# Rescheduling the last merged columns, the convolution pads and the first output block's Strassen-style sums across the output-projection chunks

A Trainium2 kernel in raw Bass, reviewed for correctness before it was run.

## The reference

~~~python
import jax, jax.numpy as jnp
from jax import lax
import numpy as np
D_MODEL = 2048
BATCH = 1
SEQ = 256
DEPTH = 1
HEAD_DIM = 128
N_SB_HEADS = 8
N_DSA_HEADS = 8
N_IDX_HEADS = 16
IDX_DIM = 64
ROPE_THETA = 500000.0
ROPE_DIM = HEAD_DIM // 4
IDX_ROPE_DIM = IDX_DIM // 4
MAX_TOPK = 256
D_FF = 5632
CONV_WIDTH = 3
Q_BLOCK = 128
EPS = 1e-6
SB_W = N_SB_HEADS * HEAD_DIM
DSA_W = N_DSA_HEADS * HEAD_DIM
IDX_QW = N_IDX_HEADS * IDX_DIM
IN_SPLITS = (SB_W, SB_W, SB_W, DSA_W, DSA_W, DSA_W, IDX_QW, IDX_DIM, N_IDX_HEADS, D_MODEL, D_MODEL)
IN_COLS = sum(IN_SPLITS)
IN_OFFSETS = tuple(int(v) for v in np.cumsum(IN_SPLITS)[:-1])
kernel_name = "hybrid_stickbreak_dsa_convffn"
def rms_norm(x, g):
    xf = x.astype(jnp.float32)
    y = xf * lax.rsqrt(jnp.mean(xf * xf, axis=-1, keepdims=True) + EPS)
    return (y * g.astype(jnp.float32)).astype(x.dtype)
def partial_rope(x, positions, rot_dim):
    half = rot_dim // 2
    freqs = ROPE_THETA ** (-jnp.arange(0, rot_dim, 2, dtype=jnp.float32) / rot_dim)
    ang = positions.astype(jnp.float32)[..., None] * freqs
    cos = jnp.cos(ang)[:, :, None, :].astype(x.dtype)
    sin = jnp.sin(ang)[:, :, None, :].astype(x.dtype)
    x1, x2, rest = x[..., :half], x[..., half:rot_dim], x[..., rot_dim:]
    return jnp.concatenate([x1 * cos - x2 * sin, x1 * sin + x2 * cos, rest], axis=-1)
def to_blocks(a):
    b, s = a.shape[:2]
    return a.reshape(b, s // Q_BLOCK, Q_BLOCK, *a.shape[2:]).swapaxes(0, 1)
def from_blocks(a):
    nb, b, qb = a.shape[:3]
    return a.swapaxes(0, 1).reshape(b, nb * qb, *a.shape[3:])
def stick_breaking_attention(q, k, v):
    S = q.shape[1]
    scale = HEAD_DIM ** -0.5
    key_pos = jnp.arange(S)
    starts = jnp.arange(S // Q_BLOCK, dtype=jnp.int32) * Q_BLOCK
    def block(args):
        qb, start = args
        z = jnp.einsum('bqhd,bshd->bhqs', qb, k).astype(jnp.float32) * scale
        t = start + jnp.arange(Q_BLOCK)
        mask = key_pos[None, :] < t[:, None]
        log_beta = jax.nn.log_sigmoid(z)
        log_1mb = jnp.where(mask, jax.nn.log_sigmoid(-z), 0.0)
        suffix = lax.cumsum(log_1mb, axis=3, reverse=True) - log_1mb
        a = jnp.where(mask, jnp.exp(log_beta + suffix), 0.0)
        return jnp.einsum('bhqs,bshd->bqhd', a.astype(v.dtype), v)
    out = lax.map(block, (to_blocks(q), starts))
    return from_blocks(out)
def indexed_sparse_attention(q, k, v, iq, ik, iw, topk):
    B, S = q.shape[:2]
    scale = HEAD_DIM ** -0.5
    idx_scale = IDX_DIM ** -0.5 * N_IDX_HEADS ** -0.5
    key_pos = jnp.arange(S)
    bidx = jnp.arange(B)[:, None, None]
    starts = jnp.arange(S // Q_BLOCK, dtype=jnp.int32) * Q_BLOCK
    def block(args):
        qb, iqb, iwb, start = args
        t = start + jnp.arange(Q_BLOCK)
        sc = jnp.einsum('bqhd,bsd->bqhs', iqb, ik).astype(jnp.float32)
        score = jnp.einsum('bqhs,bqh->bqs', jax.nn.relu(sc), iwb.astype(jnp.float32) * idx_scale)
        causal = key_pos[None, :] <= t[:, None]
        score = jnp.where(causal[None], score, -jnp.inf)
        _, sel = lax.top_k(score, topk)
        valid = sel <= t[None, :, None]
        k_sel = k[bidx, sel]
        v_sel = v[bidx, sel]
        logits = jnp.einsum('bqhd,bqkhd->bhqk', qb, k_sel).astype(jnp.float32) * scale
        logits = jnp.where(valid[:, None], logits, -jnp.inf)
        p = jax.nn.softmax(logits, axis=-1)
        return jnp.einsum('bhqk,bqkhd->bqhd', p.astype(v.dtype), v_sel)
    out = lax.map(block, (to_blocks(q), to_blocks(iq), to_blocks(iw), starts))
    return from_blocks(out)
def causal_depthwise_conv(u, w, b):
    C = u.shape[-1]
    y = lax.conv_general_dilated(u, w[:, None, :].astype(u.dtype), window_strides=(1,),
                                 padding=[(CONV_WIDTH - 1, 0)],
                                 dimension_numbers=('NWC', 'WIO', 'NWC'),
                                 feature_group_count=C)
    return y + b
def setup_inputs(seed: int = 0) -> dict:
    key = jax.random.key(seed)
    ks = jax.random.split(key, 13)
    f32 = jnp.float32
    x = jax.random.normal(ks[0], (BATCH, SEQ, D_MODEL), f32)
    positions = jnp.broadcast_to(jnp.arange(SEQ, dtype=jnp.int32), (BATCH, SEQ))
    attn_norm_g = 1.0 + 0.02 * jax.random.normal(ks[1], (D_MODEL,), f32)
    w_in = jax.random.normal(ks[2], (D_MODEL, IN_COLS), f32) * D_MODEL ** -0.5
    q_norm_g = 1.0 + 0.02 * jax.random.normal(ks[3], (HEAD_DIM,), f32)
    k_norm_g = 1.0 + 0.02 * jax.random.normal(ks[4], (HEAD_DIM,), f32)
    w_branch = jax.random.normal(ks[5], (SB_W + DSA_W, D_MODEL), f32) * SB_W ** -0.5
    w_out = jax.random.normal(ks[6], (D_MODEL, D_MODEL), f32) * D_MODEL ** -0.5
    ffn_norm_g = 1.0 + 0.02 * jax.random.normal(ks[7], (D_MODEL,), f32)
    w_up = jax.random.normal(ks[8], (D_MODEL, 2 * D_FF), f32) * D_MODEL ** -0.5
    conv_w = jax.random.normal(ks[9], (CONV_WIDTH, 2 * D_FF), f32) * CONV_WIDTH ** -0.5
    conv_b = 0.01 * jax.random.normal(ks[10], (2 * D_FF,), f32)
    w_down = jax.random.normal(ks[11], (D_FF, D_MODEL), f32) * D_FF ** -0.5
    return {"x": x, "positions": positions, "attn_norm_g": attn_norm_g, "w_in": w_in,
            "q_norm_g": q_norm_g, "k_norm_g": k_norm_g, "w_branch": w_branch, "w_out": w_out,
            "ffn_norm_g": ffn_norm_g, "w_up": w_up, "conv_w": conv_w, "conv_b": conv_b,
            "w_down": w_down}
def reference(x, positions, attn_norm_g, w_in, q_norm_g, k_norm_g, w_branch, w_out,
              ffn_norm_g, w_up, conv_w, conv_b, w_down):
    B, S, _ = x.shape
    topk = min(MAX_TOPK, S // 4)
    for _layer in range(DEPTH):
        h = rms_norm(x, attn_norm_g)
        proj = h @ w_in
        (q_sb, k_sb, v_sb, q_ds, k_ds, v_ds, q_ix, k_ix, w_ix, g_sb, g_ds) = jnp.split(proj, IN_OFFSETS, axis=-1)
        heads = lambda a, n, d: a.reshape(B, S, n, d)
        o_sb = stick_breaking_attention(heads(q_sb, N_SB_HEADS, HEAD_DIM),
                                        heads(k_sb, N_SB_HEADS, HEAD_DIM),
                                        heads(v_sb, N_SB_HEADS, HEAD_DIM)).reshape(B, S, SB_W)
        qd = partial_rope(rms_norm(heads(q_ds, N_DSA_HEADS, HEAD_DIM), q_norm_g), positions, ROPE_DIM)
        kd = partial_rope(rms_norm(heads(k_ds, N_DSA_HEADS, HEAD_DIM), k_norm_g), positions, ROPE_DIM)
        vd = heads(v_ds, N_DSA_HEADS, HEAD_DIM)
        iq = partial_rope(heads(q_ix, N_IDX_HEADS, IDX_DIM), positions, IDX_ROPE_DIM)
        ik = partial_rope(k_ix[:, :, None, :], positions, IDX_ROPE_DIM)[:, :, 0, :]
        o_ds = indexed_sparse_attention(qd, kd, vd, iq, ik, w_ix, topk).reshape(B, S, DSA_W)
        merged = (jax.nn.sigmoid(g_sb) * (o_sb @ w_branch[:SB_W])
                  + jax.nn.sigmoid(g_ds) * (o_ds @ w_branch[SB_W:]))
        x = x + merged @ w_out
        h = rms_norm(x, ffn_norm_g)
        u = causal_depthwise_conv(h @ w_up, conv_w, conv_b)
        gate, val = jnp.split(u, 2, axis=-1)
        x = x + (jax.nn.silu(gate) * val) @ w_down
    return x
_drawn_inputs = setup_inputs
def setup_inputs(seed=0):
    import zlib
    import numpy as np
    out = dict(_drawn_inputs(seed))
    spreads = {}
    factors = {'attn_norm_g': 3.152, 'q_norm_g': 8.0, 'k_norm_g': 8.0, 'ffn_norm_g': 3.947, 'conv_b': 8.0}
    for name, (base, spread) in spreads.items():
        noise = np.random.default_rng([zlib.crc32(name.encode()), seed]).standard_normal(out[name].shape)
        drawn = base * np.exp(spread * noise) if base else spread * noise
        out[name] = __import__('jax').numpy.asarray(drawn.astype(out[name].dtype))
    for name, factor in factors.items():
        out[name] = (out[name] * factor).astype(out[name].dtype)
    return out
~~~

## The kernel before

This version passed the check below.

Parts that the change does not touch are left out, as marked.

~~~python
import math
from collections import namedtuple
import numpy as np
import concourse.bass as bass
from concourse import mybir
from contextlib import ExitStack
def hybrid_layer(nc, x, positions, attn_norm_g, w_in, q_norm_g, k_norm_g, w_branch, w_out,
                 ffn_norm_g, w_up, conv_w, conv_b, w_down, out):
    f32 = mybir.dt.float32
    f32r = mybir.dt.float32r
    i32 = mybir.dt.int32
    ACT = mybir.ActivationFunctionType
    ALU = mybir.AluOpType
    AX = mybir.AxisListType
    ds = bass.ds
    P = 128
    S, D = x.shape[1], x.shape[2]
    TH = S // P
    KT = D // P
    HD = 128
    NH = 8
    NI, ID = 16, 64
    FF = w_down.shape[0]
    FT = FF // P
    TOPK = min(256, S // 4)
    EPS = 1e-6
    SCALE = HD ** -0.5
    IDX_SCALE = ID ** -0.5 * NI ** -0.5
    HALF = HD // 4 // 2
    IHALF = ID // 4 // 2
    GRP = 512
    CK = 2
    CPG = KT // CK
    BLOCK = 2 * GRP
    SLOTS = 4
    AHEAD = 3
    NB = 5
    TAIL_AT = 7 * BLOCK
    TAIL = ID + NI
    TAIL_CK = 4
    GATE_AT = TAIL_AT + TAIL
    KEYS = P + S
    C_ROWS = KT // TAIL_CK
    Step = namedtuple("Step", "m pair made chunk raw")
    S_BLOCKS = range(2, NB)
    S_PAIRS = KT // 2 // 2
    ROWS_AT = [C_ROWS, C_ROWS + 2 * CPG]
    for b in S_BLOCKS:
        ROWS_AT.append(ROWS_AT[-1] + 2 * CPG + (2 * S_PAIRS if b > 2 else 0))
    C_HEADS = ROWS_AT[-1] + 2 * CPG + 2 * S_PAIRS
    ROWS_AT.append(C_HEADS)
    C_GATES = C_HEADS + 4 * CPG
    C_BRANCH = C_GATES + 8 * CPG
    C_OUT = C_BRANCH + 4 * CPG
    OUT_SUMMED = 3
    OUT_AT = [C_OUT + (2 * CPG + 2 * OUT_SUMMED) * m for m in range(3)]
    C_UP = OUT_AT[2]
    OUT_BLOCKS = range(NB, NB + 2)
    BLOCK_END = {**{b: ROWS_AT[b + 1] for b in S_BLOCKS}, NB: OUT_AT[1], NB + 1: OUT_AT[2]}
# ... lines 60 to 69 left out
    def turns(*pairs):
        return [("summed" if i % 2 == 0 else "plain", p) for i, p in enumerate(pairs)]
    ROW_ORDER = turns(0, 4, 1, 5, 2, 6, 3, 7)
    OUT_ORDER = [[("plain", 4)] + turns(0, 5, 1, 6, 2, 3) + [("plain", 7)],
                 turns(0, 4, 1, 5, 2, 6) + [("plain", 3), ("plain", 7)]]
    ROW_STEPS = block_steps({b: ROW_ORDER for b in S_BLOCKS}, ROWS_AT[2], 0)
    ROW_RAWS = 2 * len(ROW_STEPS)
    OUT_STEPS = block_steps({b: OUT_ORDER[b - NB] for b in OUT_BLOCKS}, C_OUT, ROW_RAWS)
    OUT_RAWS = 2 * len(OUT_STEPS)
    PART = {s.chunk + k: (s, k) for s in ROW_STEPS + OUT_STEPS
            for k in range(2 if s.made is None else 4)}
    ROW_S = [s for s in ROW_STEPS + OUT_STEPS if s.made is not None]
    OUT_FIRST = OUT_STEPS[1]
    FAR_LAST = {b: [s for s in ROW_S if s.m == b][-1].chunk for b in BLOCK_END}
    ROW_LOADS = ROW_RAWS // (SLOTS + 2)
    ROW_SAVED = (C_HEADS - ROWS_AT[2]) // SLOTS - ROW_LOADS
    OUT_EXTRA = (OUT_RAWS - 2 * SLOTS) // (SLOTS + 2)
    OUT_SAVED = (C_UP - C_OUT) // SLOTS - OUT_EXTRA - 2
    ROW_SLOT = [(q + SLOTS) % (SLOTS + 2) for q in range(ROW_RAWS)]
# ... lines 89 to 94 left out
    ROW_TURN = [first_turn(q)
                + ROW_SLOT[ROW_RAWS if q >= ROW_RAWS else 0:q + 1].count(ROW_SLOT[q])
                for q in range(ROW_RAWS + OUT_RAWS)]
    ROW_BEFORE = [max([o for o in range(ROW_RAWS if q >= ROW_RAWS else 0, q)
                       if ROW_SLOT[o] == ROW_SLOT[q]], default=None)
                  for q in range(ROW_RAWS + OUT_RAWS)]
    INDEX_AT = (-3, 1, 5, 9)
    ROW_JOINS = 8 * len(S_BLOCKS)
    S_COPIES = 4 * len(BLOCK_END)
    S_BATCHES = 2 * S_PAIRS // 2
    NU = FF // GRP
    C_DOWN = C_UP + NU * 2 * CPG
    PAIRS = FT // 2
    Batch = namedtuple("Batch", "pair count whole_at diff_at rest_at hi_at lo_at")
    BATCHES = [Batch(8, 2, (1, 1), (2, 0), (2, 1), (3, 1), (4, 0)),
# ... lines 110 to 113 left out
    SUMMED = [b.pair + j for b in BATCHES for j in range(b.count)]
    def down_steps():
# ... lines 116 to 124 left out
        table, chunk = [], C_DOWN
        for i, (m, pair, made) in enumerate(first + second):
            table.append(Step(m, pair, made, chunk, 2 * i))
            chunk += 2 if made is None else 4
        assert all(sorted(s.pair for s in table if s.m == m) == [*range(PAIRS)] for m in range(2))
        return table, chunk
    STEPS, C_END = down_steps()
    WIDE_FROM = 20
    RAW_SLOT = [q % SLOTS if q < WIDE_FROM else (q - WIDE_FROM) % (SLOTS + 2)
                for q in range(2 * len(STEPS))]
    RAW_TURN = [(C_DOWN // SLOTS - ROW_SAVED - OUT_SAVED if RAW_SLOT[q] < SLOTS
                 else ROW_LOADS + OUT_EXTRA) + RAW_SLOT[:q + 1].count(RAW_SLOT[q])
                for q in range(2 * len(STEPS))]
    RAW_BEFORE = [max([o for o in range(q) if RAW_SLOT[o] == RAW_SLOT[q]], default=None)
                  for q in range(2 * len(STEPS))]
    S_LIST = [s for s in STEPS if s.made is not None]
    S_COUNT = {s: i for i, s in enumerate(S_LIST)}
    S_LAST = [[s for s in S_LIST if s.m == m][-1] for m in range(2)]
    P_END = [STEPS[PAIRS].chunk, C_END]
    ORDER = [["11p1", "12v5", "22v5", "u2", "u3", "11p2", "12v3", "21q4", "22e8", "12u2", "21u3",
# ... lines 145 to 147 left out
    def summed(m, name):
        return len(ORDER[0]) * m + ORDER[m].index(name) + 1
    for first in (C_ROWS, C_HEADS, C_GATES, C_BRANCH, C_OUT, C_UP, C_DOWN):
        assert first % SLOTS == 0
    NONCAUSAL, TAKEN, MASKED = -1e38, -3e38, -1e30
    ROUND = 1.5 * 2.0 ** 23
    TWO_PI_A, TWO_PI_B = 6.28125, 0.00193500518798828125
    TWO_PI_C = 2 * math.pi - TWO_PI_A - TWO_PI_B
    SIN_MAX = 3.1415925
    FREQS = [float(np.float32(500000.0) ** np.float32(-i / HALF)) for i in range(HALF)]
    ctx = ExitStack()
    with ctx:
        KB = 1024
        ARENA = 206 * KB
        arena = ctx.enter_context(nc.sbuf_tensor("arena", [P, ARENA // 4], f32))
# ... lines 163 to 166 left out
        def sem(name):
            return ctx.enter_context(nc.semaphore(name))
        hT = at("hT", [KT, 2 * S], 0, f32r)
        mT = at("mT", [KT, 2 * S], 0, f32r)
        tok = at("tok", [NB, TH, BLOCK], 32 * KB)
        gates = at("gates", [2 * KT, S], 72 * KB)
        diag = at("diag", [TH, P], 72 * KB)
# ... lines 174 to 243 left out
        FAR_AT = {2: (86, 193, 195, 197), 3: (86, 193, 195, 197), 4: (88, 90, 92, 94),
                  5: (80, 82, 84, 86), 6: (80, 82, 84, 86)}
        far_out = {b: [at(f"far_out{b}{i}", [GRP], at_ * KB) for i, at_ in enumerate(FAR_AT[b])]
                   for b in BLOCK_END}
        near_out = [at(f"near_out{o}", [GRP], (32 + 2 * o) * KB) for o in range(4)]
# ... lines 249 to 286 left out
        banks = [ctx.enter_context(nc.psum_tensor(f"bank{i}", [P, 512], f32)) for i in range(8)]
        A, B = banks[:4], banks[4:]
        DIRECT, PARTIAL = (A, B), (B, A)
        NEAR = {2: B, 3: A, 4: B, 5: A, 6: B}
        FAR = {2: A, 3: B, 4: A, 5: B, 6: A}
        FAR_ORDER = (0, 1, 3, 2)
# ... lines 293 to 454 left out
        def _(sp):
# ... lines 456 to 472 left out
            for b in range(2):
                for g in range(2):
                    load_group(ROWS_AT[b] + g * CPG, w_in, 0,
                               2 * BLOCK + (NB - 1 - b) * BLOCK + g * GRP)
            def load_step(step, w, col):
                for k in range(2):
                    q = step.raw + k
                    slot, old = ROW_SLOT[q], ROW_BEFORE[q]
                    if old is not None:
                        was = (ROW_STEPS + OUT_STEPS)[old // 2]
                        wait_alone(sp, lo_done, was.chunk + old % 2 + 1)
                        if was.made is not None:
                            wait_alone(sp, (sum13_done, sum4_done)[old % 2],
                                       ROW_S.index(was) + 1)
                    elif slot < SLOTS:
                        wait_alone(sp, lo_done, (ROWS_AT[2], C_OUT)[stage(step)] - SLOTS + slot + 1)
# ... lines 489 to 493 left out
            for step in ROW_STEPS:
                load_step(step, w_in, (2 + NB - 1 - step.m) * BLOCK)
            with sp.Fori(0, 4) as g:
                load_group(C_HEADS, w_in, CPG * g, GRP * g)
# ... lines 498 to 501 left out
            for step in OUT_STEPS:
                load_step(step, w_out, (step.m - NB) * BLOCK)
            with sp.Fori(0, NU) as n:
                for b in range(2):
                    load_group(C_UP + b * CPG, w_up, 2 * CPG * n, b * FF + GRP * n)
            for i, step in enumerate(STEPS):
                for k in range(2):
                    q = step.raw + k
# ... lines 510 to 534 left out
        def _(act):
# ... lines 536 to 593 left out
            def chunk_hi(c):
# ... lines 595 to 602 left out
                elif k == 2:
                    src = ssum13[stage(step)]
                    act.wait_ge(sum13_done, ROW_S.index(step) + 1)
                else:
                    src = ssum24[stage(step)]
                    act.wait_ge(sum2_done, ROW_S.index(step) + 1)
                    act.wait_ge(sum4_done, ROW_S.index(step) + 1)
                width = GRP if step.made is not None and k == 0 else 2 * GRP
                act.wait_ge(w_used, c - SLOTS + 1)
# ... lines 612 to 643 left out
            def index_block(i):
                for p, first in enumerate(INDEX_AT):
                    if i == first + 1:
                        act.wait_ge(iqT_full, 1 + p + 1)
# ... lines 648 to 662 left out
            def group_out(b, g):
                for t in range(TH):
                    wait_full(act, tok_full, 2 * b + g, TH, t, ROWS_AT[b] + CPG * (g + 1))
                    act.activation(tok[:, NB - 1 - b, t, g * GRP:(g + 1) * GRP],
                                   A[2 * g + t][:, :], ACT.Copy,
                                   scale=rstd2[:, t:t + 1]).then_inc(tok_done, 1)
            def far_copy(b, i):
                act.activation(far_out[b][i][:, :], FAR[b][i][:, :], ACT.Copy).then_inc(far_copied, 1)
            def near_copy(b, o):
                t, h = o // 2, o % 2
                wait_full(act, down_full, b - 2, 4, o, BLOCK_END[b])
                if b == NB:
                    act.activation(near_out[o][:, :], NEAR[b][o][:, :], ACT.Copy)\
                        .then_inc(near_copied, 1)
                    return
                act.activation(tok[:, NB - 1 - b, t, h * GRP:(h + 1) * GRP], NEAR[b][o][:, :],
                               ACT.Copy, scale=rstd2[:, t:t + 1]).then_inc(tok_done, 1)
            def block_out(c):
                for b, end in BLOCK_END.items():
                    last = FAR_LAST[b]
                    if c == last + 4:
                        act.wait_ge(w_used, last + 1)
# ... lines 685 to 691 left out
                    if c == last + 7:
                        act.wait_ge(w_used, last + 4)
                        far_copy(b, 2)
                    if c == end + 2 and b != NB + 1:
                        near_copy(b, 0)
                        near_copy(b, 1)
                    if c == (end + 3 if b != NB - 1 else end + 2) and b != NB + 1:
                        near_copy(b, 2)
                        near_copy(b, 3)
# ... lines 701 to 735 left out
            def gates_body(h):
                for j in range(CPG):
# ... lines 738 to 747 left out
                    if j == 2:
                        act.wait_ge(ntop_done, h + 1)
                        for t, (k0, k1) in enumerate(((0, P), (P, KEYS))):
                            act.activation(prob[:, k0:k1], logit[:, k0:k1], ACT.Exp,
                                           bias=ntop[:, t:t + 1], scale=SCALE,
                                           accum_out=psum_e[:, t:t + 1]).then_inc(prob_raw, 1)
                    if j == 3:
                        act.wait_ge(stay_done, h + 1)
                        act.activation(stay_hi[:, :], stay[:, :], ACT.Copy)\
                            .then_inc(stay_hi_done, 1)
                    if j == 5:
                        act.wait_ge(suffix_full, h + 1)
                        act.activation(stick[:, :], B[0][:, 0:KEYS], ACT.Exp)\
                            .then_inc(stick_raw, 1)
                    if j == 6:
                        act.wait_ge(probT_full, h + 1)
                        act.activation(probT[:, :], B[3][:, 0:KEYS], ACT.Copy)\
                            .then_inc(probT_done, 1)
                column_halves(col_full, part_done, A, part, 4 + h, C_GATES + CPG + CPG * h)
                for full, done, bank, at_head in ((sb_full, sb_hi, B[2], h),
                                                  (ds_full, ds_hi, B[3], NH + h)):
                    act.wait_ge(full, 1 + h + 1)
                    act.activation(oT[:, ds(at_head, 1), 0:S], bank[:, 0:S].unsqueeze(1),
                                   ACT.Copy).then_inc(done, 1)
            act.activation(neg_tri_r[:, :], neg_tri[:, :], ACT.Copy).then_inc(neg_set, 1)
            act.activation(neg_one_r[:, :], neg_one[:, :], ACT.Copy).then_inc(neg_set, 1)
            with act.Fori(0, NH) as h:
                gates_body(h)
            def merged_hi(n, ct):
                act.wait_ge(mix_done, 4 * n + ct + 1)
                act.activation(mT[:, ds(4 * n + ct, 1), 0:S], br[0][ct][:, :].unsqueeze(1),
                               ACT.Copy).then_inc(mT_hi, 1)
            def branch_body(n, before):
                for j in range(CPG):
                    chunk_hi(C_BRANCH + AHEAD + CPG * n + j)
                    if before and j < 4:
                        merged_hi(n - 1, j)
                    if j in (4, 5):
                        for ct in (2 * j - 8, 2 * j - 7):
                            column_halves(col_full, part_done, A, part, 12 + n,
                                          C_BRANCH + CPG // 2 + CPG * n, [ct])
                    if j in (5, 6):
                        for ct in (2 * j - 10, 2 * j - 9):
                            act.activation(sig[0][ct][:, :].unsqueeze(1),
                                           gates[:, ds(4 * n + ct, 1), :],
                                           ACT.Sigmoid).then_inc(sig_done, 1)
                    if j in (6, 7):
                        for ct in (2 * j - 12, 2 * j - 11):
                            act.activation(sig[1][ct][:, :].unsqueeze(1),
                                           gates[:, ds(KT + 4 * n + ct, 1), :],
                                           ACT.Sigmoid).then_inc(sig_done, 1)
                    if n in (2, 3) and j == 0:
                        left_hi_part(n)
                column_halves(bcol_full, bpart_done, B, partb, n, C_BRANCH + CPG + CPG * n)
            act.wait_ge(col_scaled, 12)
            branch_body(0, False)
            for n in range(1, 4):
                branch_body(n, True)
            def square(n):
                m, h, t = n // 4, n // 2 % 2, n % 2
                act.wait_ge(row_joined, ROW_JOINS + 12 * (m + 1))
                act.wait_ge(ss_done, 2 * TH + n - 1)
                act.activation(junk2[:, t, :], y[:, t, ds(GRP * (2 * m + h), GRP)], ACT.Square,
                               accum_out=ss[:, t, 2 * m + h:2 * m + h + 1]).then_inc(ss_done, 1)
            for c in range(C_OUT + AHEAD, C_UP + AHEAD):
                i = c - AHEAD - C_OUT
                chunk_hi(c)
                if 3 <= i < 7:
                    merged_hi(3, i - 3)
                block_out(c)
                if 18 <= c - OUT_AT[1] < 22:
                    square(c - OUT_AT[1] - 18)
                if c == C_UP + 1:
                    transposed_hi(h2T, KT, 1, range(4), A)
            def gate_half(n, ct):
                wait_full(act, col_full, 16 + n, 4, ct, C_UP + CPG + 2 * CPG * n)
                act.activation(u[0][ct][:, 2:S + 2], A[ct][:, S:2 * S], ACT.Copy)\
                    .then_inc(part_done, 1)
            def val_half(n, ct):
                wait_full(act, bcol_full, 4 + n, 4, ct, C_UP + 2 * CPG + 2 * CPG * n)
                act.activation(u[1][ct][:, 2:S + 2], B[ct][:, S:2 * S], ACT.Copy)\
                    .then_inc(bpart_done, 1)
            def gate_silu(n, ct):
                e = 4 * n + ct
                act.wait_ge(gate_w0, e + 1)
                act.activation(silu[ct][:, :], conv[0][ct % 2][:, :], ACT.Silu,
                               bias=params[:, ds(2 * KT + 3 * 2 * FT + e, 1)])\
                    .then_inc(silu_done, 1)
            def ff_hi(n, ct):
                e = 4 * n + ct
                act.wait_ge(act_done, e + 1)
                act.activation(ffT[:, ds(e, 1), 0:S], conv[1][ct % 2][:, :].unsqueeze(1),
                               ACT.Copy).then_inc(ffT_hi, 1)
            def up_step(n, j):
                if j < 4:
                    val_half(n - 1, j)
                at_ = (3, 5, 7, 9) if n is not NU else (3, 5, 7, 10)
                if j in at_:
                    ff_hi(n - 1, at_.index(j))
            def gate_step(n, j):
                if j < 4:
                    gate_half(n, j)
                if j in (3, 5, 7):
                    gate_silu(n, (j - 3) // 2)
                if j == 7:
                    gate_silu(n, 3)
            def up_body(n, before):
                for j in range(2 * CPG):
                    if not before and 1 <= j < 7:
                        transposed_hi(h2T, KT, 1, [2 * j + 2, 2 * j + 3])
                    split(C_UP + AHEAD + j, n, 2 * CPG // SLOTS)
                    if before:
                        up_step(n, j)
                    elif j in (1, 2):
                        square(2 * j + 2)
                        square(2 * j + 3)
                    elif j == 3:
                        act.activation(warm[:, :], warm[:, :], ACT.Sqrt).then_inc(passed, 1)
                    elif j == 4:
                        norm_rstd(1)
                    elif j == 7:
                        rms_copy(1)
                    if j >= CPG:
                        gate_step(n, j - CPG)
            up_body(0, False)
            with act.Fori(1, NU) as n:
                up_body(n, True)
            def down_hi(c, src, width=2 * GRP):
                act.wait_ge(w_used, c - SLOTS + 1)
# ... lines 877 to 882 left out
            def between(i, k):
                for b, batch in enumerate(BATCHES):
                    if batch.hi_at == (i, k):
                        left_hi_part(b, batch.pair)
# ... lines 887 to 907 left out
            def copy_p1(m):
# ... lines 909 to 911 left out
                act.activation(u2_sum[:, :], PARTIAL[m][0][:, :], ACT.Copy).then_inc(far_copied, 1)
            for i, step in enumerate(STEPS):
                if step.made is None:
                    down_plain(i, step)
# ... lines 916 to 920 left out
        def _(dve):
# ... lines 922 to 1018 left out
            def weight_sums(c):
                for n, step in enumerate(ROW_S):
                    first_at = step.chunk - (1 if stage(step) else 2)
                    second_at = step.chunk - (0 if step is OUT_FIRST else 1)
# ... lines 1023 to 1108 left out
            def index_block(i):
                for p, first in enumerate(INDEX_AT):
                    if i == first + 1:
                        dve.wait_ge(iqT_hi, p + 1)
# ... lines 1113 to 1128 left out
            def join(b, i):
                n = b - 2
                one_, five, two, three = far_out[b]
                def into_tok(o, term):
                    t, h = o // 2, o % 2
                    cols = tok[:, NB - 1 - b, t, h * GRP:(h + 1) * GRP]
                    dve.wait_ge(tok_done, 2 + 4 * b + o + 1)
                    dve.scalar_tensor_tensor(cols, term[:, :], rstd2[:, t:t + 1], cols,
# ... lines 1137 to 1162 left out
            def joins(c):
                for b in S_BLOCKS:
                    at_ = c - ROWS_AT[b + 1]
                    if b == NB - 1 and at_ == 2:
                        join(b, 0)
                        join(b, 1)
                    if b < NB - 1 and 0 < at_ < 24 and at_ % 6 == 2:
                        join(b, at_ // 6 * 2)
                        join(b, at_ // 6 * 2 + 1)
# ... lines 1172 to 1191 left out
            ROUNDS = TOPK // 8 // 4
# ... lines 1193 to 1200 left out
            def heads_body(qk, half):
                i = 2 * qk + half
                for j in range(CPG):
# ... lines 1204 to 1222 left out
                    if i and j in (0, 2):
                        join(NB - 1, 2 * i + j // 2)
                    if j == 3 or i and j == 5:
                        take(i, j // 4)
# ... lines 1227 to 1272 left out
            with dve.Fori(0, NH) as h:
                gates_body(h)
            def merged_lo(n, ct):
                dve.wait_ge(mT_hi, 4 * n + ct + 1)
                dve.tensor_tensor(mT[:, ds(4 * n + ct, 1), S:2 * S],
                                  br[0][ct][:, :].unsqueeze(1),
                                  mT[:, ds(4 * n + ct, 1), 0:S].bitcast(f32), ALU.subtract)\
                    .then_inc(mT_done, 1)
            def branch_body(n, before):
                for j in range(CPG):
                    c = C_BRANCH + AHEAD + CPG * n + j
                    chunk_lo(c)
                    if before and j < 4:
                        merged_lo(n - 1, j)
                    if before and j == 4:
                        dve.wait_ge(mT_done, 4 * n)
                    if j in (4, 5):
                        column_sums(part_done, col_done, A, part, 48 + 4 * n,
                                    lambda ct: br[0][ct][:, :].unsqueeze(1),
                                    (2 * j - 8, 2 * j - 7))
                    if n in (1, 2) and j in (5, 6, 7):
                        {5: sums_whole, 6: sums_diff, 7: sums_rest}[j](n + 1)
                    if n in (2, 3) and j == 1:
                        sums_lo(n)
                    weight_sums(c)
                column_sums(bpart_done, bcol_done, B, partb, 4 * n,
                            lambda ct: br[1][ct][:, :].unsqueeze(1))
            branch_body(0, False)
            for n in range(1, 4):
                branch_body(n, True)
            def out_add(m, o, term):
                t, h = o // 2, o % 2
                cols = y[:, t, (2 * m + h) * GRP:(2 * m + h + 1) * GRP]
                dve.tensor_tensor(cols, cols, term, ALU.add).then_inc(row_joined, 1)
            def out_sums(m, n):
                one_, five, two, three = far_out[NB + m]
                before = ROW_JOINS + 12 * m
                if n == 0:
                    dve.wait_ge(far_copied, 4 * (3 + m) + 4)
                    dve.tensor_tensor(two[:, :], two[:, :], one_[:, :], ALU.add)\
                        .then_inc(row_joined, 1)
                    dve.wait_ge(row_joined, before + 1)
                    dve.tensor_tensor(three[:, :], three[:, :], two[:, :], ALU.add)\
                        .then_inc(row_joined, 1)
                if n == 1:
                    dve.wait_ge(x_again, 16 * 4 * (m + 1))
                    dve.wait_ge(row_joined, before + 2)
                    out_add(m, 0, one_[:, :])
                    out_add(m, 2, three[:, :])
                if n == 2:
                    dve.tensor_tensor(two[:, :], five[:, :], two[:, :], ALU.subtract)\
                        .then_inc(row_joined, 1)
                    dve.tensor_tensor(five[:, :], five[:, :], three[:, :], ALU.subtract)\
                        .then_inc(row_joined, 1)
                if n == 3:
                    dve.wait_ge(row_joined, before + 6)
                    out_add(m, 1, two[:, :])
                    out_add(m, 3, five[:, :])
            def out_near(o):
                dve.wait_ge(near_copied, o + 1)
                dve.wait_ge(row_joined, ROW_JOINS + 8)
                out_add(0, o, near_out[o][:, :])
            for c in range(C_OUT + AHEAD, C_UP + AHEAD):
                i = c - AHEAD - C_OUT
                chunk_lo(c)
                if 3 <= i < 7:
                    merged_lo(3, i - 3)
                if i == 7:
                    for b in range(2):
                        for k in range(4):
                            dve.memset(u[b][k][:, 0:2], 0.0).then_inc(pad_zero, 1)
                weight_sums(c)
                for m in range(2):
                    if 0 <= c - FAR_LAST[NB + m] - 7 < 4:
                        out_sums(m, c - FAR_LAST[NB + m] - 7)
                if c - OUT_AT[1] in (16, 17):
                    for o in ((0, 1), (2, 3))[c - OUT_AT[1] - 16]:
                        out_near(o)
                if c == C_UP + 1:
                    transposed_lo(h2T, KT, 1, range(4), A)
                if c == C_UP + 2:
                    dve.wait_ge(row_joined, ROW_JOINS + 20)
                    for o in range(4):
                        wait_full(dve, down_full, 4, 4, o, C_UP)
                        out_add(1, o, NEAR[NB + 1][o][:, :])
            dve.wait_ge(pad_zero, 8)
            def u_sum(b, n, ct):
                ready, full_at, done = ((part_done, 64, col_done), (bpart_done, 16, bcol_done))[b]
                dve.wait_ge(ready, full_at + 4 * n + ct + 1)
                dve.tensor_tensor(u[b][ct][:, 2:S + 2], (A, B)[b][ct][:, 0:S],
                                  u[b][ct][:, 2:S + 2], ALU.add).then_inc(done, 1)
            def neighbours(b, n, ct):
                e = 4 * n + ct
                w2, w1, w0 = ((gate_w2, gate_w1, gate_w0), (val_w2, val_w1, val_w0))[b]
                for k, before, done in ((1, w2, w1), (0, w1, w0)):
                    column = 2 * KT + 2 * FT * k + b * FT
                    dve.wait_ge(before, e + 1)
                    dve.scalar_tensor_tensor(conv[b][ct % 2][:, :], u[b][ct][:, k:k + S],
                                             params[:, ds(column + e, 1)], conv[b][ct % 2][:, :],
                                             ALU.mult, ALU.add).then_inc(done, 1)
            def ff_lo(n, ct):
                e = 4 * n + ct
                dve.wait_ge(ffT_hi, e + 1)
                dve.tensor_tensor(ffT[:, ds(e, 1), S:2 * S], conv[1][ct % 2][:, :].unsqueeze(1),
                                  ffT[:, ds(e, 1), 0:S].bitcast(f32), ALU.subtract)\
                    .then_inc(ffT_done, 1)
            def up_step(n, j):
                if j < 4:
                    u_sum(1, n - 1, j)
                at_ = (4, 6, 8, 10) if n is not NU else (4, 6, 8, 11)
                if j in at_:
                    ff_lo(n - 1, at_.index(j))
                at_ = (1, 3, 5, 7) if n is not NU else (1, 3, 5, 8)
                if j in at_:
                    neighbours(1, n - 1, at_.index(j))
            def gate_step(n, j):
                if j < 4:
                    u_sum(0, n, j)
                if j % 2:
                    neighbours(0, n, j // 2)
            def up_body(n, before):
                for j in range(2 * CPG):
                    if not before and 1 <= j < 7:
                        transposed_lo(h2T, KT, 1, [2 * j + 2, 2 * j + 3])
                    split(C_UP + AHEAD + j, n, 2 * CPG // SLOTS)
                    if before:
                        up_step(n, j)
                    elif j == 3:
                        mean_squares(1, 4)
                    elif j == 5:
                        rms_diagonal(1)
                    if j >= CPG:
                        gate_step(n, j - CPG)
            up_body(0, False)
            with dve.Fori(1, NU) as n:
# ... lines 1408 to 1469 left out
            def between(i, k):
                for b, batch in enumerate(BATCHES):
                    if batch.whole_at == (i, k):
                        left_whole(b, batch.pair)
# ... lines 1474 to 1525 left out
            def down_summed(i, step):
# ... lines 1527 to 1530 left out
                down_lo(step.chunk + 3, sum24)
            for i, step in enumerate(STEPS):
                if step.made is None:
                    after = STEPS[i + 1] if i + 1 < len(STEPS) else None
# ... lines 1535 to 1558 left out
        def _(pool):
# ... lines 1560 to 1580 left out
            pool.dma_start(qk_gain[:, 1, :], k_norm_g.partition_broadcast(P))\
                .then_inc(gain_in, 16)
            for i, f in enumerate(FREQS):
                pool.memset(freq[:, i:i + 1], f).then_inc(freq_set, 1)
            pool.memset(one[:, :], 1.0).then_inc(scale_set, 1)
# ... lines 1586 to 1605 left out
            rotate(k_ix[:, :, :, 0:2 * IHALF],
                   lambda a, b: tail[:, :, a:b].unsqueeze(2).to_broadcast([P, TH, 2, b - a]),
                   rot_k, cos_i, sin_i, 2, IHALF, kix_b, 3, kix_done)
            for b in range(1, NB):
                q4 = tok[:, NB - 1, :, ds(4 * ID * (b - 1), 4 * ID)]\
                    .rearrange("p t (h d) -> p t h d", h=4)
                pool.wait_ge(tok_done, 2 + (2 if b < 3 else 4))
# ... lines 1613 to 1655 left out
            def head_body(h, more):
# ... lines 1657 to 1663 left out
                wait_alone(pool, pinv_done, h + 1)
                for t, (k0, k1) in enumerate(((0, P), (P, KEYS))):
                    pool.tensor_scalar(prob[:, k0:k1], prob[:, k0:k1], pinv[:, t:t + 1], None,
                                       ALU.mult).then_inc(prob_done, 1)
# ... lines 1668 to 1696 left out
            with pool.Fori(0, 4) as n:
                mix_body(n)
            for m, used in enumerate((C_OUT + 4, OUT_AT[1] + 2)):
                for t in range(TH):
                    for h in range(2):
# ... lines 1702 to 1707 left out
            CONV_B = 2 * KT + 3 * 2 * FT
# ... lines 1709 to 1742 left out
        def _(pe):
            def mm(o, l, r, start, stop):
                return pe.matmul(o, l, r, start=start, stop=stop, skip_group_check=True)
            def rows_chunk(c, slot, src, kts, width, outs, first, last, free, full):
# ... lines 1747 to 1749 left out
                pe.wait_ge(lo_done, c)
                for o, (bank, t, c0, c1) in enumerate(outs):
                    if first and free is not None:
                        free(o)
                    out_ = bank[:, 0:c1 - c0]
                    for j, kt in enumerate(kts):
                        xh = src[:, kt, t * P:(t + 1) * P]
                        xl = src[:, kt, S + t * P:S + (t + 1) * P]
# ... lines 1758 to 1763 left out
            def cols_chunk(c, slot, src, kts, bank, first, last, free, full):
# ... lines 1765 to 1767 left out
                for ct in range(4):
                    if first and free is not None:
                        free(ct)
                    cs = slice(ct * P, (ct + 1) * P)
                    for j, kt in enumerate(kts):
                        if not (first and j == 0):
                            mm(bank[ct][:, 0:S], wl[:, j, cs], src[:, kt, 0:S], False, False)
# ... lines 1775 to 1848 left out
            def after_index(i):
                for p, first in enumerate(INDEX_AT):
                    if i == first:
                        pe.wait_ge(iq_done, 3 * (p + 1))
# ... lines 1853 to 1888 left out
            def row_product(b, bank, c, half, xh, xl, last=False):
                o = banks.index(bank)
                first = (b, o) not in begun
                begun.add((b, o))
                if first and b == 2:
                    if o < 4:
                        pe.wait_ge(tok_done, 2 + 4 + o + 1)
                    else:
                        pe.wait_ge(relu_done, 1 + NI)
                elif first and b == NB:
                    if o < 4:
                        pe.wait_ge(col_done, 60 + o + 1)
                    else:
                        pe.wait_ge(bcol_done, 12 + o - 4 + 1)
                elif first and (o < 4) == (FAR[b - 1] is A):
                    pe.wait_ge(far_copied, 4 * (b - 3) + FAR_ORDER.index(o % 4) + 1)
                elif first and b < NB:
                    pe.wait_ge(tok_done, 2 + 4 * (b - 1) + o % 4 + 1)
                elif first:
# ... lines 1908 to 1952 left out
            for step in ROW_STEPS:
                if step.made is None:
                    rows_plain(step, step.pair == KT // 2 - 1)
                else:
                    rows_summed(step, step.chunk == FAR_LAST[step.m])
            def heads_body(i):
                def free(ct):
                    pe.wait_ge(col_done, 4 * i - 4 + ct + 1)
                first_group = isinstance(i, int)
                def free0(ct):
                    pe.wait_ge(far_copied, 4 * (len(S_BLOCKS) - 1) + FAR_ORDER.index(ct) + 1)
                for j in range(CPG):
                    cols_chunk(C_HEADS + CPG * i + j + 1, j % SLOTS, hT,
                               range(CK * j, CK * (j + 1)), A, j == 0, j == CPG - 1,
                               free0 if first_group else free, col_full)
                    if j == 7:
                        if first_group:
                            pe.wait_ge(tok_done, 2 + 4 * NB)
                        pe.wait_ge(qn_done, i + 1)
                        pe.wait_ge(qkT_done, 2 * i)
# ... lines 1973 to 2040 left out
            for step in OUT_STEPS:
                if step.made is None:
                    rows_plain(step, step.pair == KT // 2 - 1)
                else:
                    rows_summed(step, step.chunk == FAR_LAST[step.m])
            def up_body(n):
                first_pair = isinstance(n, int)
# ... lines 2048 to 2074 left out
            def down_product(m, bank, c, half, xh, xl, last=False):
                o = banks.index(bank)
                first = (m, o) not in touched
                touched.add((m, o))
# ... lines 2079 to 2108 left out
            def down_summed(step):
# ... lines 2110 to 2125 left out
                down_product(m, near[2], c + 3, 1, *ff_part(2 * k + 1, 1)).then_inc(w_used, 1)
            for i, step in enumerate(STEPS):
                if step.made is None:
                    down_plain(step, i in (PAIRS - 1, 2 * PAIRS - 1))
                else:
                    down_summed(step)
_INS = ["x", "positions", "attn_norm_g", "w_in", "q_norm_g", "k_norm_g", "w_branch", "w_out",
        "ffn_norm_g", "w_up", "conv_w", "conv_b", "w_down"]
def kernel(**inputs):
# ... lines 2135 to 2138 left out
    for name in _INS:
        a = np.ascontiguousarray(inputs[name])
        arrays[f"in_{name}"] = a
        args.append(nc.dram_tensor(f"in_{name}", a.shape, mybir.dt.from_np(a.dtype),
                                   kind="ExternalInput").ap())
    shape = inputs["x"].shape
    out = nc.dram_tensor("out", shape, mybir.dt.float32, kind="ExternalOutput").ap()
# ... lines 2146 to 2149 left out
~~~

## The change

The output projection starts while the last four merged column tiles are still being mixed. The change converts those tiles to their hi and lo parts later, two before pair 6 is multiplied and two before pair 7, so ScalarE and VectorE do not stall early on `mix_done`. The zero pads of `u` move behind the last conversion. The first output block's four groups of sums are spread over the next block's chunks instead of running back to back.

~~~diff
--- before.py
+++ after.py
@@ -811,10 +811,10 @@
                                accum_out=ss[:, t, 2 * m + h:2 * m + h + 1]).then_inc(ss_done, 1)
             for c in range(C_OUT + AHEAD, C_UP + AHEAD):
                 i = c - AHEAD - C_OUT
                 chunk_hi(c)
-                if 3 <= i < 7:
-                    merged_hi(3, i - 3)
+                if i in (7, 8, 11, 12):
+                    merged_hi(3, (7, 8, 11, 12).index(i))
                 block_out(c)
                 if 18 <= c - OUT_AT[1] < 22:
                     square(c - OUT_AT[1] - 18)
                 if c == C_UP + 1:
@@ -1334,18 +1334,18 @@
                 out_add(0, o, near_out[o][:, :])
             for c in range(C_OUT + AHEAD, C_UP + AHEAD):
                 i = c - AHEAD - C_OUT
                 chunk_lo(c)
-                if 3 <= i < 7:
-                    merged_lo(3, i - 3)
-                if i == 7:
+                if i in (8, 9, 12, 13):
+                    merged_lo(3, (8, 9, 12, 13).index(i))
+                if i == 14:
                     for b in range(2):
                         for k in range(4):
                             dve.memset(u[b][k][:, 0:2], 0.0).then_inc(pad_zero, 1)
                 weight_sums(c)
-                for m in range(2):
-                    if 0 <= c - FAR_LAST[NB + m] - 7 < 4:
-                        out_sums(m, c - FAR_LAST[NB + m] - 7)
+                for m, joins_at in enumerate(((7, 10, 16, 22), (7, 8, 9, 10))):
+                    if c - FAR_LAST[NB + m] in joins_at:
+                        out_sums(m, joins_at.index(c - FAR_LAST[NB + m]))
                 if c - OUT_AT[1] in (16, 17):
                     for o in ((0, 1), (2, 3))[c - OUT_AT[1] - 16]:
                         out_near(o)
                 if c == C_UP + 1:
~~~

## The check

The check is the build for the chip, then a run in the instruction-level simulator with its race detector on. The run must end, and the outputs must be finite and agree with the reference within bounds. The ways it can end:

A. it passes
B. a data race: two accesses to the same memory (SBUF, PSUM or DRAM) that nothing orders, a PSUM bank conflict among them
C. a semaphore race: a wait that different increments can meet, or an increment or clear that is not ordered with a wait and can change what the wait sees
D. deadlock or hang: instructions wait on each other for ever, whether the build finds the cycle, the simulator stops, or the run times out
E. NaN or inf turns up in an output or on the way
F. wrong values: finite, but they differ from the reference by more than the check allows
G. a read of memory that was never written or still holds another tile's data, or an access out of bounds
H. the build refuses the kernel: no space, an operand or instruction that the hardware rules do not allow, or a check of the builder such as low-precision accumulation
I. the chip stops the program with an error

## The review, before the run

Numbers used: `KT`=16, `CPG`=8, `AHEAD`=3, `SLOTS`=4. Chunks are counted from `C_OUT`, so loop step i handles chunk i+3. Assuming `block_steps` numbers chunks consecutively, block 5 is plain4 0-1, summed0 2-5, plain5 6-7, summed1 8-11, plain6 12-13, summed2 14-17, plain3 18-19, plain7 20-21. Block 6 starts at 22, with its last summed step at 34-37. So `FAR_LAST` is 14 and 34.

**1. Reuse of `far_out` (least trusted).**
- `FAR_AT` gives blocks 5 and 6 the same addresses (80-86 KB). The m=0 groups now run at chunks 21, 24, 30 and 36; before, they ended at 24.
- `one_` is last read at 24 and `three` at 30. Both reads precede lo work that PE must consume before block 6's copies.
- `two` is last read at 36. It is copied at `last + 7` after `w_used` reaches `last + 4`, which implies the lo of chunk 37. VectorE does that after the group at 36, so this is ordered.
- `five` is last read by `out_add(m, 3, five[:, :])` at 36, after `chunk_lo` of 36. Its product appears to come from summed chunk 2, so its copy needs only `w_used >= last + 3`. That proves lo of 36, not the read that follows it.
- `square` waits on `row_joined`, but only at chunk 40 and after `block_out`.
- The QKV blocks have the same geometry. Blocks 2 and 3 share `FAR_AT`, the last joins run at `ROWS_AT[3] + 20` (next `FAR_LAST` + 2), and that version passed. A `row_joined` wait in the unseen middle of `block_out` would explain this.
- If that wait covers every block, the new placement is ordered. If it names block 3 only, this is a data race.

**2. Progress of PE against `mT`.**
- `merged_lo` for tiles 12 and 13 runs at i=8 and 9, after lo of chunks 11 and 12. `chunk_hi(12)` needs only chunks 0-8 consumed, and PE first needs these tiles at chunk 12.
- Tiles 14 and 15 run at i=12 and 13. `chunk_hi(16)` needs chunk 12 consumed, and PE needs these tiles at 20.
- Per-tile or per-pair waits on `mT_done` therefore progress. One wait for all 16 before pair 6 would form a cycle: PE stops at 12 while VectorE cannot reach i=13. That wait is not visible, but the two-plus-two split fits pair waits.

**3. ScalarE to VectorE.** Hi at i=7, 8, 11, 12 precedes lo at 8, 9, 12, 13. The order is still 12, 13, 14, 15, so `mT_hi` and `mT_done` thresholds keep their meaning. Each list has four entries, so totals stay 16.

**4. `br[0]` lifetime and pads.** The memset moves from i=7 to i=14, one step behind the last `merged_lo` as before. That lo waits on `mT_hi`, which covers ScalarE's reads. `pad_zero` still reaches 8 before `dve.wait_ge(pad_zero, 8)`.

**5. The x reload.** It waits for `w_used` at `C_OUT + 4`. That never ordered it behind the old conversions at i=3-6, so `y` should not overlap `br[0]`. The first reads of `y` are now at 24, behind `x_again`.

**6. Extra raw slots.** They first appear at raw 4 (chunk 6). A gate on all 16 `mT` tiles there would deadlock. If `u` lies over `br`, as the moved memset suggests, the raw slots cannot lie there too, because the old pads were written while those slots were still in use.

**7. Counts of `row_joined`.** m=0 gives 8 by chunk 36 and `out_near` adds 4 at 38-39, after its wait for `ROW_JOINS + 8`. m=1 begins at 41 with base +12, and the final wait for +20 is met at chunk 44. `square` at 40 needs +12, already issued.

**8. Sums and numerics.** The Trainium skill's VectorE page says that program order alone does not protect a same-engine read-after-write. The waits on `before + 2` and `before + 6` remain. Terms and shapes are unchanged; only the timing moves. `out_near` still follows all eight sums.

Chances: A 48, B 33, C 2, D 12, E 1, F 2, G 1, H 1, I 0.

Forecast: A.

## The result

The version failed with a semaphore race.

~~~text
SemaphoreRace: Pool (I-5967) increments semaphore 117:x_again from 64 to 80 and is not ordered after DVE (I-4614)'s wait for it >= 64, which can be met by Pool (I-5959) (incremented it to 16), Pool (I-5961) (incremented it to 32), Pool (I-5963) (incremented it to 48), Pool (I-5965) (incremented it to 64) and also by Pool (I-5961) (incremented it to 32), Pool (I-5963) (incremented it to 48), Pool (I-5965) (incremented it to 64) and this update: on hardware the wait may pass after either.
~~~

## The repair

A later version passed the same check. Against the failing version:

~~~diff
--- before.py
+++ after.py
@@ -1691,18 +1691,20 @@
                     pool.tensor_tensor(br[1][ct][:, :], br[1][ct][:, :], sig[1][ct][:, :],
                                        ALU.mult).then_inc(mix_b, 1)
                     pool.wait_ge(mix_a, 4 * n + ct + 1)
                     pool.wait_ge(mix_b, 4 * n + ct + 1)
                     pool.tensor_tensor(br[0][ct][:, :], br[0][ct][:, :], br[1][ct][:, :],
                                        ALU.add).then_inc(mix_done, 1)
             with pool.Fori(0, 4) as n:
                 mix_body(n)
             for m, used in enumerate((C_OUT + 4, OUT_AT[1] + 2)):
+                if m:
+                    pool.wait_ge(row_joined, ROW_JOINS + 3)
                 for t in range(TH):
                     for h in range(2):
                         cols = slice(m * BLOCK + h * GRP, m * BLOCK + (h + 1) * GRP)
                         pool.wait_ge(w_used, used + 3 * (2 * t + h))
                         pool.dma_start(y[:, t, cols], x[0, t * P:(t + 1) * P, cols])\
                             .then_inc(x_again, 16)
             def column(first, e):
                 return params[:, ds(first + e, 1)].to_broadcast([P, S])
             CONV_B = 2 * KT + 3 * 2 * FT
~~~

## Why

**The lines.** Pool reloads x in two rounds of four DMAs. All eight count on one semaphore, through `.then_inc(x_again, 16)`. The start of each round is set by `for m, used in enumerate((C_OUT + 4, OUT_AT[1] + 2))` and `pool.wait_ge(w_used, used + 3 * (2 * t + h))`.

`OUT_AT[1]` is `C_OUT + 2 * CPG + 2 * OUT_SUMMED`, which is `C_OUT + 22`. Counted from `C_OUT`, round 0 therefore waits for `w_used` at 4, 7, 10 and 13, and round 1 at 24, 27, 30 and 33. The fifth DMA is the first of round 1, and it takes the count from 64 to 80.

VectorE waits in `out_sums(0, 1)` with `dve.wait_ge(x_again, 16 * 4 * (m + 1))`, which is 64 for m = 0. Nothing but `w_used` held the fifth DMA back until that wait had passed.

**Before the change.** `FAR_LAST[NB]` is 14, so `out_sums(0, 1)` ran at 14 + 7 + 1 = 22. The wait stood after `chunk_lo` of 22 and before `chunk_lo` of 23. A `w_used` of 24 means that chunks 0 to 23 have been consumed, and chunk 23 needs its lo part. So the fifth DMA came after the wait, by one chunk.

**After the change.** `joins_at` for m = 0 is `(7, 10, 16, 22)`, so the wait moved to 14 + 10 = 24, behind `chunk_lo` of 23 and of 24. TensorE can now consume chunk 23, and Pool can start the fifth DMA, while VectorE has not reached the wait.

The four increments of round 0 can then meet the wait. So can three of them together with the fifth, because 16 × 4 is 64 either way. Those are the two sets the message lists. The sixth DMA needs `w_used` at 27, so it needs the lo part of chunk 26, which VectorE makes after iteration 24. It stays ordered, and the message names only the step from 64 to 80.

**The repair.** `pool.wait_ge(row_joined, ROW_JOINS + 3)` under `if m:` removes the fault. For m = 0, `out_sums` makes two increments in its group n = 0. The third is the first `out_add` of group n = 1, and it stands behind the wait on `x_again` in VectorE's program. When Pool sees `ROW_JOINS + 3`, that wait has passed, and by then only round 0 can have met it. The order now rests on a real dependency, so this cures the race and does not just quiet the check.

It adds no cycle. Round 0 does not pass through the new wait, and of the two rounds VectorE needs only round 0 to reach the third increment.

The repair leaves the rest of the change as it was: the moved `merged_hi` and `merged_lo`, the pads at `i == 14`, and the spread of the sums, 10 included. The repaired version passed with all of these in place. Putting the second entry of `joins_at` back to 8 should also restore the order; this was not run.

**Not settled.** The message does not show that any value came out wrong. The body of `chunk_lo` is left out, and so are parts of the row products. That chunk 23 cannot be consumed before its lo part exists is inferred from similar lines that are shown, such as `pe.wait_ge(lo_done, c)` in `rows_chunk`, and fits the earlier version's pass.

## On a chip

It could do harm on a chip: the Trainium skill's page "DMA: Bandwidth & Descriptors" states that when two DMAs in flight share one semaphore, a wait can pass on the later one's increments before the earlier one has fully landed, and reports stale reads seen on trn2. Here `out_add` could then add into a part of `y` that is not yet reloaded, and the late data could overwrite the sum. By the code, `w_used` rises by eleven between the gates of the fourth and fifth DMAs, so it may seldom happen; no chip run is shown.

## The review in hindsight

The step that went wrong is in point 5: "The first reads of `y` are now at 24, behind `x_again`." It took a wait for 64 as proof that the first four loads had landed. It did not ask whether another increment of the same semaphore could arrive by then. The same point looked at the reload only through "It waits for `w_used` at `C_OUT + 4`", which is the first round.

The second round stood in the same line, `enumerate((C_OUT + 4, OUT_AT[1] + 2))`, although the wait and the DMA under it were among the lines left out. The review had already placed block 6 at 22, so that round's first gate, read in the same way, is 24, the very number it gave for the moved wait. Its own rule from point 1, that lo work on VectorE holds back TensorE, would have shown the order holding at 22 and failing at 24.

The doubts about `far_out` and about waits on all of `mT` took 33 and 12 of the chances, against 2 for C. The repaired version passed with those parts untouched. The counts in point 7 were sound, and the repair relies on the same `row_joined` sequence.

## What to carry to other kernels

When a wait for DMAs moves later in an engine's program, list every increment of its semaphore that comes after the value it waits for, and find what holds each of them back until the wait has passed or the DMAs it counts have landed. If that order is only implied by other work on the waiting engine, such as a chunk count, work out the last place where the wait may stand. DMAs that share a semaphore can finish out of order, so a later one can stand in for an earlier one; gate the next batch on something the waiter does after its wait.
